# A change to a kernel

A Trainium2 kernel in Tile for eight cores. Each change is traced through the code before it is run; then its result is given, and at the end why.

## The inputs

From the reference program:

~~~python
D_MODEL = 1024
BATCH = 1
SEQ = 512
DEPTH = 1
CHUNK = 64
MIX_A_WIDTH = D_MODEL // 2
MIX_B_WIDTH = D_MODEL - MIX_A_WIDTH
A_GROUPS = 8
A_GROUP_DIM = MIX_A_WIDTH // A_GROUPS
A_BLOCK = 128
B_HEADS = 8
B_HEAD_DIM = MIX_B_WIDTH // B_HEADS
B_LEFT_CHUNKS = 8
B_BAND = (B_LEFT_CHUNKS + 1) * CHUNK
REL_CLIP = 128
PEER_HEADS = 8
PEER_NKEYS = 128
PEER_EXPERTS = PEER_NKEYS * PEER_NKEYS
PEER_QDIM = 256
PEER_HALF = PEER_QDIM // 2
PEER_TOPK = 16
PEER_TOKEN_BLOCK = 128
IN_COLS = 2 * MIX_A_WIDTH + 3 * MIX_B_WIDTH
EPS = 1e-6
NEG_INF = -1e30
kernel_name = "hybrid_gmlp_chunkattn_peer_block"
_drawn_inputs = setup_float32
def setup_float32(seed: int = 0) -> dict:
    key = jax.random.key(0)
    ks = jax.random.split(key, 16)
    f32 = jnp.float32
    nrm = lambda k, shape, sc: jax.random.normal(k, shape, f32) * sc
    return {
        "x": nrm(ks[0], (BATCH, SEQ, D_MODEL), 1.0),
        "ln_mix_g": 1.0 + nrm(ks[1], (DEPTH, D_MODEL), 0.02),
        "w_in": nrm(ks[2], (DEPTH, D_MODEL, IN_COLS), D_MODEL ** -0.5),
        "gmlp_norm_g": 1.0 + nrm(ks[3], (DEPTH, MIX_A_WIDTH), 0.02),
        "gmlp_w_s": nrm(ks[4], (DEPTH, A_GROUPS, A_BLOCK, A_BLOCK), A_BLOCK ** -0.5),
        "gmlp_b_s": 1.0 + nrm(ks[5], (DEPTH, A_GROUPS, A_BLOCK), 0.1),
        "q_norm_g": 1.0 + nrm(ks[6], (DEPTH, B_HEAD_DIM), 0.02),
        "k_norm_g": 1.0 + nrm(ks[7], (DEPTH, B_HEAD_DIM), 0.02),
        "rel_bias": nrm(ks[8], (DEPTH, B_HEADS, 2 * REL_CLIP + 1), 0.1),
        "w_out": nrm(ks[9], (DEPTH, D_MODEL, D_MODEL), D_MODEL ** -0.5),
        "ln_ffn_g": 1.0 + nrm(ks[10], (DEPTH, D_MODEL), 0.02),
        "peer_w_query": nrm(ks[11], (DEPTH, D_MODEL, PEER_HEADS * PEER_QDIM), D_MODEL ** -0.5),
        "peer_sub_keys": nrm(ks[12], (DEPTH, PEER_HEADS, 2, PEER_NKEYS, PEER_HALF), PEER_HALF ** -0.5),
        "peer_u": nrm(ks[13], (DEPTH, PEER_EXPERTS, D_MODEL), D_MODEL ** -0.5),
        "peer_v": nrm(ks[14], (DEPTH, PEER_EXPERTS, D_MODEL), 0.1),
    }
def setup_float32(seed=0):
    import zlib
    import numpy as np
    out = dict(_drawn_inputs(seed))
    spreads = {}
    factors = {'ln_mix_g': 3.742,
     'gmlp_norm_g': 23.152,
     'q_norm_g': 8.0,
     'k_norm_g': 8.0,
     'rel_bias': 23.138,
     'ln_ffn_g': 64.0,
     'gmlp_b_s': 3.573}
    for name, (base, spread) in spreads.items():
        noise = np.random.default_rng([zlib.crc32(name.encode()), seed]).standard_normal(out[name].shape)
        drawn = base * np.exp(spread * noise) if base else spread * noise
        out[name] = __import__('jax').numpy.asarray(drawn.astype(out[name].dtype))
    for name, factor in factors.items():
        out[name] = (out[name] * factor).astype(out[name].dtype)
    return out
def setup_inputs():
    return {k: jnp.asarray(v).astype(jnp.bfloat16) for k, v in setup_float32(0).items()}
~~~

## The kernel

This version passes the check below.

~~~python
import collections
import contextlib
import concourse.bass as bass
from concourse import mybir
F32 = mybir.dt.float32
BF = mybir.dt.bfloat16
FR = mybir.dt.float32r
FH = mybir.dt.float16
U32 = mybir.dt.uint32
I32 = mybir.dt.int32
AF = mybir.ActivationFunctionType
ALU = mybir.AluOpType
AX = mybir.AxisListType
ET = mybir.EngineType
GROUPS = [list(range(8))]
EPS = 1e-6
NT = 6
NEG = -1e30
STARTS = [0, 16, 24, 29, 33, 36, 38, 40] + list(range(42, 50))
COUNTS = [16, 8, 5, 4, 3, 2, 2, 2]
def input_shard_spec():
    c = ("core_a", "core_b", "hbm")
    return {
        "gmlp_norm_g": (None, c),
        "gmlp_w_s": (None, c, None, None),
        "gmlp_b_s": (None, c, None),
        "rel_bias": (None, c, None),
        "peer_w_query": (None, None, c),
        "peer_sub_keys": (None, c, None, None, None),
        "peer_u": (None, c, None),
        "peer_v": (None, c, None),
    }
def kernel(tc, ins, outs):
    with tc.manual_schedule(engines={ET.PE, ET.Activation, ET.DVE, ET.SP}):
        _body(tc, ins, outs)
def _body(tc, ins, outs):
    nc = tc.nc
    V, S, P, T, Y = nc.vector, nc.scalar, nc.gpsimd, nc.tensor, nc.sync
    def exchange(out, in_, stream, behind=(), **kw):
        block = nc.cur_bb.bb.instructions
        n = len(block)
        with tc.collective(replica_groups=GROUPS, shared_outs=[out], sems=1, stream=stream) as cc:
            (sem,) = cc.sems
            inc = cc.remote_dma_broadcast_einops(out, in_, remote_sem=sem, **kw)
            cc.wait_inc(sem, inc, acquire=[out])
        for first in behind:
            after(first, next(i for i in block[n:] if i.engine == ET.Pool), "ahead of the exchange on its engine")
        return block[-1]
    def inst(i):
        return i if isinstance(i, mybir.Instruction) else i.ins
    def after(first, then, reason):
        tc.add_manual_dep(inst(then), inst(first).name, mybir.DependencyInfo(mybir.DependencyClass.Sync, mybir.DependencyReason.DATA), reason=reason)
    with contextlib.ExitStack() as st:
        sb = st.enter_context(tc.tile_pool(name="sb", bufs=1))
        tk = st.enter_context(tc.tile_pool(name="tk", bufs=1))
        ps = st.enter_context(tc.tile_pool(name="ps", bufs=1, space=bass.MemoryType.PSUM))
        dr = st.enter_context(tc.tile_pool(name="dr", bufs=1, space=bass.MemoryType.DRAM))
        def psA(shape, dt, name):
            return ps.tile(shape, dt, name=name, tag="A", bufs=2)
        def psB(shape, dt, name):
            return ps.tile(shape, dt, name=name, tag="B", bufs=2)
        def psC(shape, dt, name):
            return ps.tile(shape, dt, name=name, tag="C", bufs=2)
        def psU(shape, dt, name):
            return ps.tile(shape, dt, name=name, tag="U", bufs=2)
        early = contextlib.ExitStack()
        er = early.enter_context(tc.tile_pool(name="early", bufs=1))
        first = contextlib.ExitStack()
        fr = first.enter_context(tc.tile_pool(name="first", bufs=1, side="right"))
        fill = collections.deque()
        def F(engines):
            for e in engines:
                if fill:
                    fill.popleft()(e)
        pid = S.partition_id()
        idb = sb.tile([128, 128], BF, name="idb")
        P.memset(idb[:], 1.0)
        P.affine_select(out=idb[:], in_=idb[:], pattern=[[-1, 128]], compare_op=ALU.is_equal, fill=0.0, base=0, channel_multiplier=1)
        vecs = sb.tile([32, 128], BF, name="vecs")
        V.memset(vecs[:], 0.0)
        Y.dma_start(out=vecs[0:8, :], in_=ins["ln_mix_g"][0].rearrange("(k p) -> k p", p=128))
        x = [er.tile([128, 1024], BF, name="xin", tag="big", bufs=6) for _ in range(4)]
        def load_x(a):
            Y.dma_start(out=x[a][:], in_=ins["x"][0][128 * a:128 * a + 128, :])
        win = fr.tile([128, 8, 5, 64], BF, name="win")
        def load_w(eng, index, j):
            eng.dma_start(
                out=win[:, :, j, :],
                in_=ins["w_in"][0][:, bass.ds(index * 64 + 512 * j, 64)].rearrange("(k p) c -> p k c", p=128),
            )
        for j in range(3):
            load_w(S, pid, j)
        rb = er.tile([1, 257], BF, name="rb")
        Y.dma_start(out=rb[:], in_=ins["rel_bias"][0])
        load_x(0)
        load_x(1)
        dum = sb.tile([1, 8], F32, name="dum")
        V.memset(dum[:], 0.0)
        S.activation(out=dum[:, 0:1], in_=dum[:, 1:2], func=AF.Gelu_apprx_tanh)
        pidy = Y.partition_id()
        load_w(Y, pidy, 3)
        load_w(Y, pidy, 4)
        load_x(2)
        load_x(3)
        wsr = er.tile([128, 128], BF, name="wsr")
        Y.dma_start(out=wsr[:], in_=ins["gmlp_w_s"][0, 0])
        sk = er.tile([128, 2, 128], BF, name="sk")
        gvb = er.tile([128, 64], BF, name="gvb")
        Y.dma_start(out=gvb[:], in_=ins["gmlp_norm_g"][0].partition_broadcast(128))
        UT = sb.tile([128, 16, 8, 128], BF, name="UT")
        for i in range(NT):
            Y.dma_start_transpose(out=UT[:, i], in_=ins["peer_u"][0][128 * i:128 * i + 128, :])
        Y.dma_start(out=sk[:], in_=ins["peer_sub_keys"][0, 0].rearrange("h k d -> k h d"))
        P.dma_start(out=vecs[17:18, 0:64], in_=ins["q_norm_g"][0:1, :])
        P.dma_start(out=vecs[18:19, 0:64], in_=ins["k_norm_g"][0:1, :])
        P.dma_start(out=vecs[8:16, :], in_=ins["ln_ffn_g"][0].rearrange("(k p) -> k p", p=128))
        P.dma_start(out=vecs[16:17, :], in_=ins["gmlp_b_s"][0])
        idf = sb.tile([128, 128], F32, name="idf")
        P.tensor_copy(idf[:], idb[:])
        idr = sb.tile([128, 128], FR, name="idr")
        P.tensor_copy(idr[:], idf[:])
        ones = sb.tile([32, 128], F32, name="ones")
        V.memset(ones[:], 1.0)
        onesb = sb.tile([128, 1], BF, name="onesb")
        V.memset(onesb[:], 1.0)
        pw = sb.tile([128, 8], F32, name="pw")
        V.memset(pw[:], -0.5)
        idz = sb.tile([32, 64], BF, name="idz")
        V.memset(idz[:], 0.0)
        V.tensor_copy(idz[:, 0:32], idb[0:32, 0:32])
        cst = sb.tile([128, 2, 16], BF, name="cst")
        for j in range(16):
            V.memset(cst[:, 0, j:j + 1], float(STARTS[j]))
            V.memset(cst[:, 1, j:j + 1], float(STARTS[j] - (STARTS[j - 1] if j else 0)))
        erow = er.tile([1, 640], BF, name="erow")
        V.memset(erow[:, 639:640], 0.0)
        warm = psA([128, 8, 128], BF, "warm")
        def dummy(n):
            for i in range(n):
                T.transpose(warm[:, i % 8, :], idb[:], idb[:])
        dummy(10)
        def warmup(n):
            w = psU([128, 8, 128], BF, "u_p")
            for i in range(n):
                T.transpose(w[:, i % 8, :], idb[:], idb[:])
        gcol = sb.tile([128, 32], F32, name="gcol")
        gcol_p = psC([128, 8], BF, "gcol_p")
        T.transpose(gcol_p[:], vecs[0:8, :], idb[0:8, 0:8])
        V.tensor_copy(gcol[:, 0:8], gcol_p[:])
        def rsqrt_mean(out, ss, n):
            V.tensor_scalar(out=out, in0=ss, scalar1=1.0 / n, scalar2=EPS, op0=ALU.mult, op1=ALU.add)
            return P.tensor_tensor(out=out, in0=out, in1=pw[0:out.shape[0], 0:out.free_size()], op=ALU.pow)
        wp = fr.tile([128, 8, 5, 64], FR, name="wp")
        for j in range(5):
            P.tensor_copy(wp[:, :, j, :], win[:, :, j, :])
        ssx = er.tile([128, 4], F32, name="ssx")
        rx = er.tile([128, 4], F32, name="rx")
        junk = er.tile([128, 1024], BF, name="junk")
        uvg = er.tile([128, 4, 2, 64], F32, name="uvg")
        qkv = er.tile([128, 4, 3, 64], F32, name="qkv")
        va = er.tile([128, 4, 64], BF, name="va")
        ssv = [er.tile([128, 2], F32, name=f"ssv{h}") for h in range(2)]
        ssvr = [er.tile([128, 8, 2], F32, name=f"ssvr{h}") for h in range(2)]
        xT = [fr.tile([128, 8, 256], FR, name=f"xT{h}") for h in range(2)]
        xts = {}
        def transpose_x(a):
            xts[a] = psB([128, 8, 128], BF, "xt_p")
            for k in range(8):
                T.transpose(xts[a][:, k, :], x[a][:, 128 * k:128 * k + 128], idb[:])
        def evac_x(a):
            h, j = a // 2, a % 2
            pt = xts[a]
            V.tensor_tensor(out=xT[h][:, :, 128 * j:128 * j + 128], in0=pt[:], in1=gcol[:, 0:8].unsqueeze(2).to_broadcast([128, 8, 128]), op=ALU.mult)
        def square_x(a):
            S.activation(out=junk[:], in_=x[a][:], func=AF.Square, accum_out=ssx[:, a:a + 1])
        pps = {}
        def project(a):
            h, j = a // 2, a % 2
            pp = psU([128, 512], F32, "proj_p")
            for k in range(8):
                T.matmul(pp[:, 0:320], lhsT=xT[h][:, k, 128 * j:128 * j + 128], rhs=wp[:, k, :, :].rearrange("p j c -> p (j c)"), start=(k == 0), stop=(k == 7))
            pps[a] = pp
        def proj_act(a):
            h, j = a // 2, a % 2
            S.activation(out=uvg[:, a, :, :].rearrange("p j c -> p (j c)"), in_=pps[a][:, 0:128], func=AF.Gelu_apprx_tanh, scale=rx[:, a:a + 1])
            S.activation(out=junk[:, 0:64], in_=uvg[:, a, 1, :], func=AF.Square, accum_out=ssv[h][:, j:j + 1])
        def proj_dve(a):
            V.tensor_scalar(out=qkv[:, a, :, :].rearrange("p j c -> p (j c)"), in0=pps[a][:, 128:320], scalar1=rx[:, a:a + 1], scalar2=None, op0=ALU.mult)
        V.tensor_copy(erow[:, 0:383], rb[:, 256:257].to_broadcast([1, 383]))
        rev = bass.AP(rb[:].tensor, rb[:, 256:257].offset, [list(rb[:].ap[0]), [-1, 256]])
        V.tensor_copy(erow[:, 383:639], rev)
        escr = dr.tile([1, 640], BF, name="escr")
        P.dma_start(out=escr[:], in_=erow[:])
        biasr = er.tile([128, 512], BF, name="biasr")
        eap = escr[:]
        bias_in = P.dma_start(out=biasr[:], in_=bass.AP(eap.tensor, eap.offset, [[1, 128], [1, 512]]))
        gqk = er.tile([64, 1], F32, name="gqk")
        gm1 = er.tile([128, 1], F32, name="gm1")
        gm2 = er.tile([1, 1], F32, name="gm2")
        wT = er.tile([128, 128], FR, name="wT")
        kyT = er.tile([128, 2, 128], FR, name="kyT")
        gmax = sb.tile([128, 1], F32, name="gmax")
        gsc = er.tile([128, 8], F32, name="gsc")
        ginv = er.tile([128, 1], F32, name="ginv")
        cps = {}
        def consts_a():
            gcol2_p = psC([128, 32], BF, "gcol2_p")
            T.transpose(gcol2_p[:], vecs[:], idb[0:32, 0:32])
            V.tensor_copy(gcol[:, 8:32], gcol2_p[:, 8:32])
            V.tensor_tensor(out=gqk[:], in0=gcol[0:64, 17:18], in1=gcol[0:64, 18:19], op=ALU.mult)
            V.tensor_reduce(out=gm1[:], in_=gcol[:, 8:16], axis=AX.X, op=ALU.max, apply_absolute_value=True)
        def consts_b():
            gm_p = psC([1, 128], F32, "gm_p")
            T.transpose(gm_p[:], gm1[:], idf[:])
            wt_p = psC([128, 128], BF, "wt_p")
            T.transpose(wt_p[:], wsr[:], idb[:])
            V.tensor_reduce(out=gm2[:], in_=gm_p[:], axis=AX.X, op=ALU.max)
            V.tensor_copy(wT[:], wt_p[:])
            V.memset(wT[64:128, 0:64].bitcast(F32), 0.0)
        def consts_d():
            sk_p = psC([128, 2, 128], BF, "sk_p")
            T.transpose(sk_p[:, 0, :], sk[:, 0, :], idb[:])
            T.transpose(sk_p[:, 1, :], sk[:, 1, :], idb[:])
            V.tensor_copy(kyT[:], sk_p[:])
        def consts_c():
            gmx_p = psC([128, 1], F32, "gmx_p")
            T.matmul(gmx_p[:], lhsT=ones[0:1, :], rhs=gm2[:], start=True, stop=True)
            V.tensor_scalar(out=gmax[:], in0=gmx_p[:], scalar1=1e-30, scalar2=None, op0=ALU.max)
            V.reciprocal(ginv[:], gmax[:])
            V.tensor_scalar(out=gsc[:], in0=gcol[:, 8:16], scalar1=ginv[:], scalar2=None, op0=ALU.mult)
        xo = []
        for h in range(2):
            xh = er.tile([32, 1024], BF, name=f"xo{h}")
            for j in range(2):
                Y.dma_start(out=xh[16 * j:16 * j + 16, :], in_=ins["x"][0][bass.ds(pidy * 16 + 128 * (2 * h + j), 16), :])
            xo.append(xh)
        wo = er.tile([128, 8, 1024], BF, name="wo")
        wq = er.tile([128, 8, 256], BF, name="wq")
        def load_wo(pieces, then=None):
            for i, hf in pieces:
                d = Y.dma_start(
                    out=wo[64 * hf:64 * hf + 64, 4 * i:4 * i + 4, :],
                    in_=ins["w_out"][0][512 * hf + 256 * i:512 * hf + 256 * i + 256, :].rearrange("(r p) d -> p r d", p=64),
                )
                if then is not None:
                    after(then, d, "the exchange goes first")
        def load_wq(then):
            d = Y.dma_start(out=wq[:], in_=ins["peer_w_query"][0].rearrange("(k p) c -> p k c", p=128))
            after(then, d, "the exchange goes first")
        U = []
        def load_u(n, then):
            for _ in range(n):
                i = NT + len(U)
                ui = er.tile([128, 1024], BF, name="ui", tag="big", bufs=6)
                d = Y.dma_start(out=ui[:], in_=ins["peer_u"][0][128 * i:128 * i + 128, :])
                after(then, d, "the exchange goes first")
                U.append(ui)
        def ut(i):
            def f(eng):
                u_p = psU([128, 8, 128], BF, "u_p")
                for k in range(8):
                    T.transpose(u_p[:, k, :], U[i - NT][:, 128 * k:128 * k + 128], idb[:])
                if eng == "v":
                    V.tensor_copy(UT[:, i], u_p[:])
                else:
                    S.activation(out=UT[:, i], in_=u_p[:], func=AF.Copy)
            return f
        for i in range(NT, 16):
            fill.append(ut(i))
        kT = er.tile([64, 512], FR, name="kT")
        rq, kn, qT, qkps = {}, {}, {}, {}
        pows = []
        def norm_a(h):
            t0, t1 = 2 * h, 2 * h + 2
            sq = er.tile([128, 2, 2, 64], F32, name="sq", bufs=2)
            V.tensor_tensor(out=sq[:], in0=qkv[:, t0:t1, 0:2, :], in1=qkv[:, t0:t1, 0:2, :], op=ALU.mult)
            r = er.tile([128, 4], F32, name="rqk", bufs=2)
            V.tensor_reduce(out=r[:], in_=sq[:].rearrange("p a j c -> p (a j) c"), axis=AX.X, op=ALU.add)
            pows.append(rsqrt_mean(r[:], r[:], 64.0))
            rq[h] = r[:].rearrange("p (a j) -> p a j", j=2)
            V.tensor_copy(va[:, t0:t1], qkv[:, t0:t1, 2, :])
            qk_p = psB([64, 2, 256], F32, "qk_p")
            for j in range(2):
                T.transpose(qk_p[:, 0, 128 * j:128 * j + 128], qkv[:, t0 + j, 0, :], idf[:])
            qkps[h] = qk_p
        def norm_b(h):
            t0, t1 = 2 * h, 2 * h + 2
            kn[h] = kk = er.tile([128, 2, 64], F32, name="kn", bufs=2)
            V.tensor_tensor(out=kk[:], in0=qkv[:, t0:t1, 1, :], in1=rq[h][:, :, 1].unsqueeze(2).to_broadcast([128, 2, 64]), op=ALU.mult)
        def norm_c(h):
            kk = kn[h]
            for j in range(2):
                T.transpose(qkps[h][:, 1, 128 * j:128 * j + 128], kk[:, j, :], idf[:])
            q = er.tile([64, 256], FR, name="qT", bufs=2)
            V.tensor_scalar(out=q[:], in0=qkps[h][:, 0, :], scalar1=gqk[:], scalar2=0.125, op0=ALU.mult, op1=ALU.mult)
            S.activation(out=kT[:, 256 * h:256 * h + 256], in_=qkps[h][:, 1, :], func=AF.Copy)
            qT[h] = q
        mix = [er.tile([128, 2, 128], F32, name=f"mix{h}") for h in range(2)]
        sps, prs, dens = {}, {}, {}
        def att_s(a):
            h, j = a // 2, a % 2
            n = 128 * (a + 1)
            s_p = psA([128, 512], F32, "s_p")
            T.matmul(s_p[:, 0:n], lhsT=qT[h][:, 128 * j:128 * j + 128], rhs=kT[:, 0:n], start=True, stop=True)
            sps[a] = s_p
        def att_max(a):
            h, j = a // 2, a % 2
            n = 128 * (a + 1)
            ss = er.tile([128, 512], F32, name="ss", bufs=2)
            V.scalar_tensor_tensor(out=ss[:, 0:n], in0=sps[a][:, 0:n], scalar=rq[h][:, j, 0:1], in1=bias[:, 512 - n:512], op0=ALU.mult, op1=ALU.add)
            nmx = er.tile([128, 1], F32, name="nmx", bufs=2)
            den = er.tile([128, 1], F32, name="den", bufs=2)
            V.tensor_reduce(out=nmx[:], in_=ss[:, 0:n], axis=AX.X, op=ALU.max, negate=True)
            pr = er.tile([128, 512], BF, name="pr", bufs=2)
            S.activation(out=pr[:, 0:n], in_=ss[:, 0:n], func=AF.Exp, bias=nmx[:], accum_out=den[:])
            prs[a], dens[a] = pr, den
        def att_t(a):
            pT_p = psB([128, 4, 128], BF, "pT_p")
            for i in range(a + 1):
                T.transpose(pT_p[:, i, :], prs[a][:, 128 * i:128 * i + 128], idb[:])
            pT = er.tile([128, 4, 128], BF, name="pT", bufs=2)
            V.tensor_copy(pT[:, 0:a + 1, :], pT_p[:, 0:a + 1, :])
            rden = er.tile([128, 1], F32, name="rden", bufs=2)
            V.reciprocal(rden[:], dens[a][:])
            prs[a], dens[a] = pT, rden
        def att_o(a):
            h, j = a // 2, a % 2
            o_p = psC([128, 64], F32, "o_p")
            for i in range(a + 1):
                T.matmul(o_p[:], lhsT=prs[a][:, i, :], rhs=va[:, i, :], start=(i == 0), stop=(i == a))
            V.tensor_scalar(out=mix[h][:, j, 64:128], in0=o_p[:], scalar1=dens[a][:], scalar2=None, op0=ALU.mult)
        rvs, vns = {}, {}
        def gate_a(h):
            rv = er.tile([128, 2], F32, name="rv", bufs=2)
            V.tensor_reduce(out=rv[:], in_=ssvr[h][:].rearrange("p r f -> p f r"), axis=AX.X, op=ALU.add)
            rsqrt_mean(rv[:], rv[:], 512.0)
            rvs[h] = rv
        def gate_b(h):
            t0, t1 = 2 * h, 2 * h + 2
            vn = er.tile([128, 2, 64], FR, name="vn", bufs=2)
            for j in range(2):
                V.scalar_tensor_tensor(out=vn[:, j, :], in0=uvg[:, t0 + j, 1, :], scalar=rvs[h][:, j:j + 1], in1=gvb[:], op0=ALU.mult, op1=ALU.mult)
            sp_p = psC([128, 2, 64], F32, "sp_p")
            T.matmul(sp_p[:].rearrange("p a c -> p (a c)"), lhsT=wT[:], rhs=vn[:].rearrange("p a c -> p (a c)"), start=True, stop=True)
            V.scalar_tensor_tensor(out=mix[h][:, :, 0:64], in0=sp_p[:], scalar=gcol[:, 16:17], in1=uvg[:, t0:t1, 0, :], op0=ALU.add, op1=ALU.mult)
        mR = {}
        mixdone = []
        got_m = []
        def mix_t(h):
            m_p = psB([128, 2, 128], F32, "m_p")
            for j in range(2):
                T.transpose(m_p[:, j, :], mix[h][:, j, :], idf[:])
            mT = er.tile([128, 8, 2, 2, 16], BF, name=f"mT{h}")
            m_v = m_p[:].rearrange("p a (s t) -> p s a t", t=16)
            V.tensor_copy(mT[:, :, 0], m_v)
            mixdone.append(V.tensor_tensor(out=mT[:, :, 1], in0=m_v, in1=mT[:, :, 0], op=ALU.subtract))
            m = er.tile([128, 8, 64], BF, name=f"mR{h}")
            got_m.append(exchange(m[:], mT[:].rearrange("p s h a t -> p s (h a t)"), "m", rearrange="R p S f -> S p R f", behind=(bias_in, pows[0])))
            mR[h] = m
        got = []
        x1ps = {}
        x1n = {}
        x1T, xa, xgs, r1s, sqs = {}, {}, {}, {}, {}
        def x1_rest(h):
            x1_e(h)
            yield
            x1_b(h)
            yield
            G(1)
            F("s")
            x1_c(h)
            yield
        def mix_rest(h):
            gate_b(h)
            yield
            att_t(2 * h + 1)
            yield
            att_o(2 * h)
            yield
            att_o(2 * h + 1)
            yield
            mix_t(h)
            yield
        def x1_a(h):
            x1_p = psC([128, 8, 2, 32], F32, "x1_p")
            for r in range(-1, 8):
                for k in range(8):
                    o = x1_p[:, k, :, :].rearrange("p h t -> p (h t)")
                    if r < 0:
                        T.matmul(o, lhsT=xo[h][:, 128 * k:128 * k + 128], rhs=idz[:], start=(k == 0), stop=False)
                    else:
                        m = T.matmul(o, lhsT=wo[:, r, 128 * k:128 * k + 128], rhs=mR[h][:, r, :], start=False, stop=(r == 7 and k == 7))
                    if r == 0 and k == 0:
                        got.append(m)
            x1ps[h] = x1_p
        def x1_e(h):
            x1_p = x1ps[h]
            xl = er.tile([128, 8, 32], F32, name="xl", bufs=2)
            S.activation(out=xl[:], in_=x1_p[:, :, 1, :], func=AF.Copy)
            x1 = er.tile([128, 8, 32], FR, name=f"x1T{h}")
            V.tensor_tensor(out=x1[:], in0=x1_p[:, :, 0, :], in1=xl[:], op=ALU.add)
            x1T[h] = x1
            sqx = er.tile([128, 8, 32], BF, name="sqx", bufs=2)
            S.activation(out=sqx[:], in_=x1[:].bitcast(F32), func=AF.Square)
            xg = er.tile([128, 8, 32], F32, name="xg", bufs=2)
            V.tensor_tensor(out=xg[:], in0=x1[:].bitcast(F32), in1=gsc[:].unsqueeze(2).to_broadcast([128, 8, 32]), op=ALU.mult)
            xgs[h], sqs[h] = xg, sqx
        def x1_n(h):
            x1n[h] = sb.tile([32, 1024], F32, name=f"x1n{h}")
            for dh in range(2):
                n_p = psC([32, 512], F32, "n_p")
                for k in range(4):
                    T.matmul(n_p[:, 128 * k:128 * k + 128], lhsT=x1T[h][:, 4 * dh + k, :], rhs=idr[:], start=True, stop=True)
                S.activation(out=x1n[h][:, 512 * dh:512 * dh + 512], in_=n_p[:], func=AF.Copy)
        def x1_b(h):
            ssx_p = psC([32, 1], F32, "ssx_p")
            for k in range(8):
                T.matmul(ssx_p[:], lhsT=sqs[h][:, k, :], rhs=onesb[:], start=(k == 0), stop=(k == 7))
            r1 = er.tile([32, 1], F32, name="r1", bufs=2)
            rsqrt_mean(r1[:], ssx_p[:], 1024.0)
            r1s[h] = r1
        def x1_c(h):
            dg = er.tile([32, 32], F32, name="dg", bufs=2)
            V.tensor_scalar(out=dg[:], in0=idf[0:32, 0:32], scalar1=r1s[h][:], scalar2=None, op0=ALU.mult)
            r1_p = psC([128, 32], F32, "r1_p")
            T.matmul(r1_p[:], lhsT=ones[:], rhs=dg[:], start=True, stop=True)
            xb = er.tile([128, 8, 32], FH, name=f"xb{h}")
            V.tensor_tensor(out=xb[:], in0=xgs[h][:], in1=r1_p[:].unsqueeze(1).to_broadcast([128, 8, 32]), op=ALU.mult)
            xah = sb.tile([128, 8, 8, 32], FH, name=f"xa{h}")
            exchange(xah[:].rearrange("p r k t -> p r (k t)"), xb[:].rearrange("p k t -> p (k t)"), "x", repeat="R p f -> S p R f", behind=(bias_in, pows[0]))
            xa[h] = xah
        sc = {}
        qlast = []
        def query(h):
            qq_p = psA([128, 2, 256], F32, "qq_p")
            for hf in range(2):
                for k in range(8):
                    m = T.matmul(qq_p[:, hf, :], lhsT=wq[:, k, 128 * hf:128 * hf + 128], rhs=xa[h][:, :, k, :].rearrange("p r (a t) -> p a r t", a=2), start=(k == 0), stop=(k == 7))
            got.append(m)
            qq = er.tile([128, 2, 256], FR, name="qq", bufs=2)
            V.tensor_scalar(out=qq[:], in0=qq_p[:], scalar1=gmax[:], scalar2=None, op0=ALU.mult)
            return qq
        def scores(h, qq):
            sch = sb.tile([128, 2, 2, 128], F32, name=f"sc{h}")
            sc_p = psC([128, 2, 2, 128], F32, "sc_p")
            for j in range(2):
                for hf in range(2):
                    m = T.matmul(sc_p[:, j, hf, :], lhsT=qq[:, hf, 128 * j:128 * j + 128], rhs=kyT[:, hf, :], start=True, stop=True)
            S.activation(out=sch[:], in_=sc_p[:], func=AF.Copy)
            sc[h] = sch
            qlast.append(m)
        hT = [sb.tile([128, 16, 2, 128], BF, name=f"hT{h}") for h in range(2)]
        H = collections.deque()
        hp = [None]
        def h_unit(h, i):
            def f():
                if i % 2 == 0:
                    hp[0] = psA([128, 2, 256], F32, "h_p")
                for k in range(8):
                    T.matmul(hp[0][:, i % 2, :], lhsT=UT[:, i, k, :], rhs=xa[h][:, :, k, :].rearrange("p r (a t) -> p a r t", a=2), start=(k == 0), stop=(k == 7))
                if i % 2 == 1:
                    S.activation(out=hT[h][:, i - 1:i + 1].rearrange("p i a t -> p i (a t)"), in_=hp[0][:], func=AF.Gelu_apprx_tanh, scale=gmax[:])
            return f
        for h in range(2):
            for i in range(16):
                H.append((h, i, h_unit(h, i)))
        done_u = [16 - len(fill)]
        def G(n=1):
            for _ in range(min(n, len(H))):
                h, i, f = H.popleft()
                while fill and 16 - len(fill) <= i:
                    F("s")
                f()
        tks, sls = {}, {}
        def topk_a(h):
            v16 = tk.tile([128, 2, 2, 16], F32, name="v16", bufs=2)
            ix = tk.tile([128, 2, 16, 2], U32, name="ix", bufs=2)
            rows = [(a, hf) for a in range(2) for hf in range(2)]
            tmps = {}
            for step in range(5):
                for a, hf in rows:
                    row = sc[h][:, a, hf, :]
                    if step == 0:
                        V.max(v16[:, a, hf, 0:8], row)
                        yield
                    elif step == 1:
                        tmps[a, hf] = tk.tile([128, 128], F32, name="tmp", bufs=4)
                        V.match_replace(tmps[a, hf][:], v16[:, a, hf, 0:8], row, -3.0e38)
                        yield
                    elif step == 2:
                        V.max(v16[:, a, hf, 8:16], tmps[a, hf][:])
                        yield
                    elif step == 3:
                        V.max_index(ix[:, hf, 0:8, a], v16[:, a, hf, 0:8], row)
                        yield
                    else:
                        V.max_index(ix[:, hf, 8:16, a], v16[:, a, hf, 8:16], tmps[a, hf][:])
                        yield
            tks[h] = (v16, ix)
        def topk_b(h):
            v16, ix = tks[h]
            cand = tk.tile([128, 2, 50], F32, name="cand", bufs=2)
            for j, n in enumerate(COUNTS):
                V.tensor_tensor(out=cand[:, :, STARTS[j]:STARTS[j] + n], in0=v16[:, :, 1, 0:n], in1=v16[:, :, 0, j:j + 1].to_broadcast([128, 2, n]), op=ALU.add)
                yield
            V.tensor_tensor(out=cand[:, :, 42:50], in0=v16[:, :, 0, 8:16], in1=v16[:, :, 1, 0:1].to_broadcast([128, 2, 8]), op=ALU.add)
            yield
            best = tk.tile([128, 2, 16], F32, name="best", bufs=2)
            pos = tk.tile([128, 16, 2], U32, name="pos", bufs=2)
            tmp = tk.tile([128, 2, 50], F32, name="tmpc", bufs=2)
            for a in range(2):
                V.max(best[:, a, 0:8], cand[:, a, :])
                yield
            ixb = tk.tile([128, 2, 16, 2], BF, name="ixb", bufs=2)
            V.tensor_copy(ixb[:], ix[:])
            yield
            for a in range(2):
                V.match_replace(tmp[:, a, :], best[:, a, 0:8], cand[:, a, :], -3.0e38)
                yield
            di0 = tk.tile([128, 16, 2], BF, name="di0", bufs=2)
            V.tensor_copy(di0[:, 0:1, :], ixb[:, 0, 0:1, :])
            yield
            for a in range(2):
                V.max(best[:, a, 8:16], tmp[:, a, :])
                yield
            V.tensor_tensor(out=di0[:, 1:16, :], in0=ixb[:, 0, 1:16, :], in1=ixb[:, 0, 0:15, :], op=ALU.subtract)
            yield
            for a in range(2):
                V.max_index(pos[:, 0:8, a], best[:, a, 0:8], cand[:, a, :])
                yield
                V.max_index(pos[:, 8:16, a], best[:, a, 8:16], tmp[:, a, :])
                yield
            ee = tk.tile([128, 2, 16], F32, name="ee", bufs=2)
            V.tensor_tensor(out=ee[:], in0=best[:], in1=best[:, :, 0:1].to_broadcast([128, 2, 16]), op=ALU.subtract)
            yield
            tks[h] = (ixb, di0, pos, ee)
        def softmax_exp(h):
            ee = tks[h][3]
            S.activation(out=ee[:], in_=ee[:], func=AF.Tanh, scale=0.5)
        def topk_c(h):
            ixb, di0, pos, th = tks[h]
            ee = tk.tile([128, 2, 16], F32, name="ee2", bufs=2)
            V.tensor_scalar(out=ee[:], in0=th[:], scalar1=-1.0, scalar2=1.0, op0=ALU.mult, op1=ALU.add)
            yield
            V.reciprocal(ee[:], ee[:])
            yield
            V.scalar_tensor_tensor(out=ee[:], in0=th[:], scalar=1.0, in1=ee[:], op0=ALU.add, op1=ALU.mult)
            yield
            posb = tk.tile([128, 32], BF, name="posb", bufs=2)
            V.tensor_copy(posb[:], pos[:].rearrange("p k a -> p (k a)"))
            yield
            slot = tk.tile([128, 3, 2, 16], BF, name="slot", bufs=2)
            ge = tk.tile([128, 16, 32], BF, name="ge", bufs=1)
            V.tensor_tensor(out=ge[:], in0=posb[:].unsqueeze(1).to_broadcast([128, 16, 32]), in1=cs[:, 0], op=ALU.is_ge)
            yield
            m12 = tk.tile([128, 16, 2, 32], BF, name="m12", bufs=1)
            V.tensor_tensor(out=m12[:, :, 1, :], in0=ge[:], in1=cs[:, 1], op=ALU.mult)
            yield
            V.tensor_tensor(out=m12[:, :, 0, :].rearrange("p j (k a) -> p j k a", a=2), in0=ge[:].rearrange("p j (k a) -> p j k a", a=2), in1=di0[:].unsqueeze(2).to_broadcast([128, 16, 16, 2]), op=ALU.mult)
            yield
            for w in (8, 4, 2, 1):
                V.tensor_tensor(out=m12[:, 0:w], in0=m12[:, 0:w], in1=m12[:, w:2 * w], op=ALU.add)
                yield
            k2 = tk.tile([128, 32], BF, name="k2", bufs=2)
            V.tensor_tensor(out=k2[:], in0=posb[:], in1=m12[:, 0, 1], op=ALU.subtract)
            yield
            V.tensor_copy(slot[:, 0].rearrange("p a k -> p k a"), m12[:, 0, 0].rearrange("p (k a) -> p k a", a=2))
            yield
            m3 = tk.tile([128, 16, 32], BF, name="m3", bufs=1)
            m3v = m3[:].rearrange("p j (k a) -> p j k a", a=2)
            V.tensor_tensor(out=m3v, in0=k2[:].rearrange("p (k a) -> p k a", a=2).unsqueeze(1).to_broadcast([128, 16, 16, 2]), in1=iot[:, 0:16, 0:2].unsqueeze(2).to_broadcast([128, 16, 16, 2]), op=ALU.is_equal)
            yield
            es = tk.tile([128, 2], F32, name="es", bufs=2)
            V.tensor_reduce(out=es[:], in_=ee[:], axis=AX.X, op=ALU.add)
            yield
            V.tensor_tensor(out=m3v, in0=m3v, in1=ixb[:, 1].unsqueeze(2).to_broadcast([128, 16, 16, 2]), op=ALU.mult)
            yield
            V.reciprocal(es[:], es[:])
            yield
            for w in (8, 4, 2, 1):
                V.tensor_tensor(out=m3[:, 0:w], in0=m3[:, 0:w], in1=m3[:, w:2 * w], op=ALU.add)
                yield
                if w == 8:
                    V.tensor_tensor(out=slot[:, 2], in0=ee[:], in1=es[:].unsqueeze(2).to_broadcast([128, 2, 16]), op=ALU.mult)
                    yield
            V.tensor_copy(slot[:, 1].rearrange("p a k -> p k a"), m3[:, 0].rearrange("p (k a) -> p k a", a=2))
            yield
            sls[h] = slot
        srecv = {}
        def slots(h):
            slot = sls[h]
            ssend = tk.tile([16, 3, 8, 2, 16], BF, name="ssend", bufs=1)
            sp = psB([16, 3, 2, 128], BF, "slot_p")
            for q in range(3):
                for a in range(2):
                    T.transpose(sp[:, q, a, :], slot[:, q, a, :], idb[:])
            for q in range(3):
                V.tensor_copy(ssend[:, q], sp[:, q].rearrange("p a (s t) -> p s a t", t=16))
            sr = tk.tile([128, 3, 32], BF, name=f"srecv{h}")
            exchange(sr[:], ssend[:].rearrange("k q s a t -> k q (s a t)"), "s", rearrange="R k q (S t) -> S (R k) q t", behind=(mixdone[0],))
            srecv[h] = sr
        wrs, cr = {}, {}
        def w_prep(h):
            i1 = tk.tile([128, 32], I32, name="i1", bufs=2)
            V.tensor_copy(i1[:], srecv[h][:, 0, :])
            yield
            lo = tk.tile([128, 32], I32, name="lo", bufs=2)
            V.tensor_scalar(out=lo[:], in0=i1[:], scalar1=15, scalar2=None, op0=ALU.bitwise_and)
            yield
            hi = tk.tile([128, 32], I32, name="hi", bufs=2)
            V.tensor_scalar(out=hi[:], in0=i1[:], scalar1=4, scalar2=None, op0=ALU.logical_shift_right)
            yield
            lohi = tk.tile([128, 2, 32], BF, name="lohi", bufs=2)
            V.tensor_copy(lohi[:, 0], lo[:])
            yield
            V.tensor_copy(lohi[:, 1], hi[:])
            yield
            Rr = lt.tile([128, 16, 4, 8], BF, name="Rr", bufs=2)
            V.tensor_tensor(out=Rr[:], in0=lohi[:, 0].rearrange("p (g t) -> p g t", t=8).unsqueeze(1).to_broadcast([128, 16, 4, 8]), in1=iot[:, 0:16, :].unsqueeze(2).to_broadcast([128, 16, 4, 8]), op=ALU.is_equal)
            yield
            Cg = lt.tile([128, 8, 4, 8], BF, name="Cg", bufs=2)
            V.tensor_tensor(out=Cg[:], in0=lohi[:, 1].rearrange("p (g t) -> p g t", t=8).unsqueeze(1).to_broadcast([128, 8, 4, 8]), in1=iot[:, 0:8, :].unsqueeze(2).to_broadcast([128, 8, 4, 8]), op=ALU.is_equal)
            yield
            V.tensor_tensor(out=Cg[:], in0=Cg[:], in1=srecv[h][:, 2, :].rearrange("p (g t) -> p g t", t=8).unsqueeze(1).to_broadcast([128, 8, 4, 8]), op=ALU.mult)
            yield
            cr[h] = (Cg, Rr)
        ws_t = {}
        ab = {}
        def w_onehots(h, g):
            Cg, Rr = cr[h]
            A = lt.tile([128, 8, 16, 8], BF, name="A", bufs=3)
            Bm = lt.tile([128, 128, 8], BF, name="Bm", bufs=3)
            V.tensor_tensor(out=Bm[:], in0=srecv[h][:, 1, 8 * g:8 * g + 8].unsqueeze(1).to_broadcast([128, 128, 8]), in1=iot[:], op=ALU.is_equal)
            yield
            V.tensor_tensor(out=A[:], in0=Cg[:, :, g, :].unsqueeze(2).to_broadcast([128, 8, 16, 8]), in1=Rr[:, :, g, :].unsqueeze(1).to_broadcast([128, 8, 16, 8]), op=ALU.mult)
            ab[h, g] = (A, Bm)
            yield
        def w_mm(h, g):
            a = 2 * h + g // 2
            if g % 2 == 0:
                ws_t[a] = lt.tile([128, 8, 16, 16], BF, name="ws", bufs=2)
                wrs[a] = lt.tile([128, 8, 16, 16], BF, name="wr", bufs=4)
            A, Bm = ab[h, g]
            Av = A[:].rearrange("p c r t -> p (c r) t")
            for hh in range(2):
                w_p = psB([128, 4, 128], F32, "w_p")
                for t in range(4):
                    T.matmul(w_p[:, t, :], lhsT=Bm[:, :, 4 * hh + t], rhs=Av[:, :, 4 * hh + t], start=True, stop=True)
                o = 8 * (g % 2) + 4 * hh
                S.activation(out=ws_t[a][:].rearrange("p c i t -> p (c i) t")[:, :, o:o + 4], in_=w_p[:].rearrange("p t i -> p i t"), func=AF.Copy)
            if g % 2 == 1:
                exchange(wrs[a][:].rearrange("p c i t -> p c (i t)"), ws_t[a][:].rearrange("p c i t -> p c (i t)"), "w", rearrange="R p S f -> S p R f")
        def weight(a):
            h, j = a // 2, a % 2
            for i4 in range(4):
                hv = hT[h][:, 4 * i4:4 * i4 + 4, j, :].rearrange("p i (r t) -> p i r t", t=16)
                V.tensor_tensor(out=hv, in0=hv, in1=wrs[a][:, :, 4 * i4:4 * i4 + 4, :].rearrange("p r i t -> p i r t"), op=ALU.mult)
        def weave(*gens):
            gens = list(gens)
            while gens:
                for g in list(gens):
                    if next(g, None) is None and g.gi_frame is None:
                        gens.remove(g)
        def chain(*gens):
            for g in gens:
                yield from g
        transpose_x(0)
        evac_x(0)
        dummy(8)
        transpose_x(1)
        evac_x(1)
        square_x(0)
        square_x(1)
        rsqrt_mean(rx[:, 0:2], ssx[:, 0:2], 1024.0)
        square_x(2)
        consts_a()
        dummy(10)
        transpose_x(2)
        project(0)
        evac_x(2)
        project(1)
        proj_act(0)
        proj_dve(0)
        transpose_x(3)
        proj_act(1)
        S.activation(out=dum[:, 2:3], in_=uvg[0:1, 1, 0, 0:1], func=AF.Exp)
        proj_dve(1)
        norm_a(0)
        load_wo([(0, 0)])
        got_n = exchange(ssvr[0][:], ssv[0][:], "n", repeat="R p f -> S p R f", behind=(bias_in, pows[0]))
        load_wo([(0, 1), (1, 0), (1, 1)], got_n)
        consts_b()
        evac_x(3)
        warmup(13)
        flip = er.tile([128, 128], BF, name="flip")
        P.memset(flip[:], 1.0)
        P.affine_select(out=flip[:], in_=flip[:], pattern=[[1, 128]], compare_op=ALU.is_equal, fill=0.0, base=-127, channel_multiplier=1)
        bias_p = psA([128, 512], F32, "bias_p")
        T.matmul(bias_p[:], lhsT=flip[:], rhs=biasr[:], start=True, stop=True)
        bias = er.tile([128, 512], BF, name="bias")
        S.activation(out=bias[:], in_=bias_p[:], func=AF.Copy)
        warmup(6)
        norm_b(0)
        norm_c(0)
        warmup(8)
        V.memset(bias[0:64, 448:512], NEG)
        att_s(0)
        att_s(1)
        warmup(14)
        att_max(0)
        att_max(1)
        square_x(3)
        att_t(0)
        consts_c()
        warmup(5)
        att_t(1)
        att_o(0)
        gate_a(0)
        att_o(1)
        rsqrt_mean(rx[:, 2:4], ssx[:, 2:4], 1024.0)
        project(2)
        gate_b(0)
        mix_t(0)
        load_wq(got_m[0])
        project(3)
        proj_act(2)
        proj_act(3)
        S.activation(out=dum[:, 2:3], in_=uvg[0:1, 3, 0, 0:1], func=AF.Exp)
        proj_dve(2)
        proj_dve(3)
        norm_a(1)
        got_n = exchange(ssvr[1][:], ssv[1][:], "n", repeat="R p f -> S p R f", behind=(pows[1], mixdone[0]))
        load_u(3, got_n)
        first.close()
        vp = st.enter_context(tc.tile_pool(name="vp", bufs=1, side="right", reuse_waits="tile"))
        consts_d()
        norm_b(1)
        warmup(4)
        x1_a(0)
        x1_e(0)
        norm_c(1)
        x1_b(0)
        att_s(2)
        att_s(3)
        x1_c(0)
        x1_n(0)
        F("s")
        att_max(2)
        gate_a(1)
        att_max(3)
        S.activation(out=dum[:, 4:5], in_=dens[3][0:1, :], func=AF.Gelu_apprx_tanh)
        att_t(2)
        F("s")
        warmup(8)
        qq0 = query(0)
        load_u(7, got[1])
        G(1)
        scores(0, qq0)
        weave(topk_a(0), mix_rest(1))
        VV = vp.tile([128, 16, 1024], BF, name="VV")
        vd = []
        def load_v():
            for i in range(16):
                d = Y.dma_start(out=VV[:, i, :], in_=ins["peer_v"][0][128 * i:128 * i + 128, :])
                after(qlast[1] if i < 3 else vd[i - 3], d, "the second half's queries come first, then three loads in flight")
                vd.append(d)
        io_i = sb.tile([128, 128], I32, name="io_i")
        late = P.iota(io_i[:], pattern=[[1, 128]], base=0, channel_multiplier=0)
        after(mixdone[1], late, "off the first part's way")
        iot = sb.tile([128, 128, 8], BF, name="iot")
        P.tensor_copy(iot[:], io_i[:].unsqueeze(2).to_broadcast([128, 128, 8]))
        cs = sb.tile([128, 2, 16, 32], BF, name="cs")
        late = P.tensor_copy(cs[:], cst[:].unsqueeze(3).to_broadcast([128, 2, 16, 32]))
        after(mixdone[1], late, "off the first part's way")
        G(1)
        F("s")
        G(1)
        F("s")
        weave(topk_b(0))
        softmax_exp(0)
        x1_a(1)
        F("s")
        tc0 = topk_c(0)
        for _ in range(6):
            next(tc0)
        weave(x1_rest(1), tc0)
        for _ in range(4):
            G(1)
            F("s")
        slots(0)
        x1_n(1)
        qq1 = query(1)
        G(1)
        scores(1, qq1)
        load_v()
        early.close()
        lt = st.enter_context(tc.tile_pool(name="late", bufs=1, reuse_waits="tile"))
        weave(w_prep(0))
        G(4)
        weave(topk_a(1), chain(*[w_onehots(0, g) for g in range(4)]))
        for g in range(4):
            w_mm(0, g)
            G(1)
        weave(topk_b(1))
        softmax_exp(1)
        weave(topk_c(1))
        G(7)
        slots(1)
        weight(0)
        G(3)
        weave(w_prep(1))
        for g in range(4):
            weave(w_onehots(1, g))
            G(1)
            w_mm(1, g)
        sel = sb.tile([128, 3, 16], BF, name="sel")
        V.memset(sel[:], 0.0)
        with nc.allow_low_precision(reason="sum of one-hots"):
            V.tensor_reduce(out=sel[:, 1, :], in_=idb[:].rearrange("p (r t) -> p t r", t=16), axis=AX.X, op=ALU.add)
        G(len(H))
        def v_block(a, c, n):
            h, j = a // 2, a % 2
            y_p = psA([128, 512], F32, "y_p")
            for i in range(16):
                T.matmul(y_p[:, 0:n], lhsT=hT[h][:, i, j, :], rhs=VV[:, i, c:c + n], start=(i == 0), stop=(i == 15))
            ys = lt.tile([128, 512], BF, name="ys", bufs=2)
            S.activation(out=ys[:, 0:n], in_=y_p[:, 0:n], func=AF.Copy)
            yr = lt.tile([128, 512], BF, name="yr", bufs=2)
            exchange(yr[:, 0:n], ys[:, 0:n], "y", rearrange="R (S t) f -> S (R t) f")
            return yr
        def finish(a, c, n, yr):
            h, j = a // 2, a % 2
            o_p = psC([32, 512], F32, "fin_p")
            T.matmul(o_p[:, 0:n], lhsT=sel[:, 1 - j:3 - j, :].rearrange("p z t -> p (z t)"), rhs=yr[:, 0:n], start=True, stop=True)
            ob = lt.tile([32, 512], BF, name="ob", bufs=2)
            V.tensor_tensor(out=ob[:, 0:n], in0=o_p[:, 0:n], in1=x1n[h][:, c:c + n], op=ALU.add)
            of = lt.tile([128, 512], BF, name="of", bufs=2)
            exchange(of[:, 0:n], ob[16 * j:16 * j + 16, 0:n], "o", repeat="R p f -> S (R p) f")
            Y.dma_start(out=outs[0][0][128 * a:128 * a + 128, c:c + n], in_=of[:, 0:n])
        prev = None
        blocks = [(a, 512 * dh, 512) for a in range(4) for dh in range(2)][:-1] + [(3, 512, 256), (3, 768, 256)]
        for a, c, n in blocks:
            yr = v_block(a, c, n)
            if c == 0 and a < 3:
                weight(a + 1)
            if prev:
                finish(*prev)
            prev = (a, c, n, yr)
        finish(*prev)
~~~

## The check

Each version is built for the chip and then run in the instruction-level simulator with its race detector on. The run must end, and the outputs must be finite and agree with the reference within bounds. A version can fail by a data race, a semaphore race, a deadlock, NaN or inf, wrong values, a read of memory that it has not written, or a refusal by the build. The simulator fills memory that was never written with NaN and refuses most reads of bytes that still belong to an earlier tile. Tile gives a tile its slot at its first write; tiles of one tag take their slots in the order in which the code first writes them, while other ready work may be reordered; a deadlock over slots is found when the kernel is built.

## Change 1, to the kernel above

~~~diff
--- before.py
+++ after.py
@@ -296,7 +296,7 @@
             S.activation(out=kT[:, 256 * h:256 * h + 256], in_=qkps[h][:, 1, :], func=AF.Copy)
             qT[h] = q
         mix = [er.tile([128, 2, 128], F32, name=f"mix{h}") for h in range(2)]
-        sps, prs, dens = {}, {}, {}
+        sps, prs, dens, maxes = {}, {}, {}, []
         def att_s(a):
             h, j = a // 2, a % 2
             n = 128 * (a + 1)
@@ -310,7 +310,7 @@
             V.scalar_tensor_tensor(out=ss[:, 0:n], in0=sps[a][:, 0:n], scalar=rq[h][:, j, 0:1], in1=bias[:, 512 - n:512], op0=ALU.mult, op1=ALU.add)
             nmx = er.tile([128, 1], F32, name="nmx", bufs=2)
             den = er.tile([128, 1], F32, name="den", bufs=2)
-            V.tensor_reduce(out=nmx[:], in_=ss[:, 0:n], axis=AX.X, op=ALU.max, negate=True)
+            maxes.append(V.tensor_reduce(out=nmx[:], in_=ss[:, 0:n], axis=AX.X, op=ALU.max, negate=True))
             pr = er.tile([128, 512], BF, name="pr", bufs=2)
             S.activation(out=pr[:, 0:n], in_=ss[:, 0:n], func=AF.Exp, bias=nmx[:], accum_out=den[:])
             prs[a], dens[a] = pr, den
@@ -340,6 +340,10 @@
             vn = er.tile([128, 2, 64], FR, name="vn", bufs=2)
             for j in range(2):
                 V.scalar_tensor_tensor(out=vn[:, j, :], in0=uvg[:, t0 + j, 1, :], scalar=rvs[h][:, j:j + 1], in1=gvb[:], op0=ALU.mult, op1=ALU.mult)
+            vns[h] = vn
+        def gate_c(h):
+            t0, t1 = 2 * h, 2 * h + 2
+            vn = vns[h]
             sp_p = psC([128, 2, 64], F32, "sp_p")
             T.matmul(sp_p[:].rearrange("p a c -> p (a c)"), lhsT=wT[:], rhs=vn[:].rearrange("p a c -> p (a c)"), start=True, stop=True)
             V.scalar_tensor_tensor(out=mix[h][:, :, 0:64], in0=sp_p[:], scalar=gcol[:, 16:17], in1=uvg[:, t0:t1, 0, :], op0=ALU.add, op1=ALU.mult)
@@ -363,23 +367,13 @@
         x1T, xa, xgs, r1s, sqs = {}, {}, {}, {}, {}
         def x1_rest(h):
             x1_e(h)
+            G(1)
             yield
             x1_b(h)
             yield
+            F("s")
             G(1)
-            F("s")
             x1_c(h)
-            yield
-        def mix_rest(h):
-            gate_b(h)
-            yield
-            att_t(2 * h + 1)
-            yield
-            att_o(2 * h)
-            yield
-            att_o(2 * h + 1)
-            yield
-            mix_t(h)
             yield
         def x1_a(h):
             x1_p = psC([128, 8, 2, 32], F32, "x1_p")
@@ -615,10 +609,10 @@
             yield
             V.tensor_copy(lohi[:, 1], hi[:])
             yield
-            Rr = lt.tile([128, 16, 4, 8], BF, name="Rr", bufs=2)
+            Rr = tk.tile([128, 16, 4, 8], BF, name="Rr", bufs=1)
             V.tensor_tensor(out=Rr[:], in0=lohi[:, 0].rearrange("p (g t) -> p g t", t=8).unsqueeze(1).to_broadcast([128, 16, 4, 8]), in1=iot[:, 0:16, :].unsqueeze(2).to_broadcast([128, 16, 4, 8]), op=ALU.is_equal)
             yield
-            Cg = lt.tile([128, 8, 4, 8], BF, name="Cg", bufs=2)
+            Cg = tk.tile([128, 8, 4, 8], BF, name="Cg", bufs=1)
             V.tensor_tensor(out=Cg[:], in0=lohi[:, 1].rearrange("p (g t) -> p g t", t=8).unsqueeze(1).to_broadcast([128, 8, 4, 8]), in1=iot[:, 0:8, :].unsqueeze(2).to_broadcast([128, 8, 4, 8]), op=ALU.is_equal)
             yield
             V.tensor_tensor(out=Cg[:], in0=Cg[:], in1=srecv[h][:, 2, :].rearrange("p (g t) -> p g t", t=8).unsqueeze(1).to_broadcast([128, 8, 4, 8]), op=ALU.mult)
@@ -678,6 +672,7 @@
         transpose_x(2)
         project(0)
         evac_x(2)
+        consts_b()
         project(1)
         proj_act(0)
         proj_dve(0)
@@ -688,10 +683,8 @@
         norm_a(0)
         load_wo([(0, 0)])
         got_n = exchange(ssvr[0][:], ssv[0][:], "n", repeat="R p f -> S p R f", behind=(bias_in, pows[0]))
-        load_wo([(0, 1), (1, 0), (1, 1)], got_n)
-        consts_b()
         evac_x(3)
-        warmup(13)
+        warmup(14)
         flip = er.tile([128, 128], BF, name="flip")
         P.memset(flip[:], 1.0)
         P.affine_select(out=flip[:], in_=flip[:], pattern=[[1, 128]], compare_op=ALU.is_equal, fill=0.0, base=-127, channel_multiplier=1)
@@ -708,6 +701,7 @@
         att_s(1)
         warmup(14)
         att_max(0)
+        load_wo([(0, 1), (1, 0), (1, 1)], maxes[0])
         att_max(1)
         square_x(3)
         att_t(0)
@@ -720,6 +714,7 @@
         rsqrt_mean(rx[:, 2:4], ssx[:, 2:4], 1024.0)
         project(2)
         gate_b(0)
+        gate_c(0)
         mix_t(0)
         load_wq(got_m[0])
         project(3)
@@ -749,14 +744,22 @@
         gate_a(1)
         att_max(3)
         S.activation(out=dum[:, 4:5], in_=dens[3][0:1, :], func=AF.Gelu_apprx_tanh)
-        att_t(2)
-        F("s")
-        warmup(8)
+        gate_b(1)
+        warmup(10)
         qq0 = query(0)
         load_u(7, got[1])
+        att_t(2)
+        att_t(3)
+        gate_c(1)
         G(1)
         scores(0, qq0)
-        weave(topk_a(0), mix_rest(1))
+        att_o(2)
+        att_o(3)
+        G(1)
+        mix_t(1)
+        weave(topk_a(0))
+        F("s")
+        G(1)
         VV = vp.tile([128, 16, 1024], BF, name="VV")
         vd = []
         def load_v():
@@ -772,35 +775,41 @@
         cs = sb.tile([128, 2, 16, 32], BF, name="cs")
         late = P.tensor_copy(cs[:], cst[:].unsqueeze(3).to_broadcast([128, 2, 16, 32]))
         after(mixdone[1], late, "off the first part's way")
-        G(1)
-        F("s")
-        G(1)
-        F("s")
+        F("s")
+        G(1)
         weave(topk_b(0))
         softmax_exp(0)
         x1_a(1)
-        F("s")
         tc0 = topk_c(0)
-        for _ in range(6):
+        for _ in range(4):
             next(tc0)
         weave(x1_rest(1), tc0)
-        for _ in range(4):
-            G(1)
-            F("s")
+        F("s")
+        G(1)
+        F("s")
+        G(1)
+        F("s")
+        qq1 = query(1)
+        G(1)
+        F("s")
+        scores(1, qq1)
+        G(1)
         slots(0)
-        x1_n(1)
-        qq1 = query(1)
-        G(1)
-        scores(1, qq1)
+        F("s")
+        G(1)
+        F("s")
+        G(1)
+        F("s")
         load_v()
         early.close()
         lt = st.enter_context(tc.tile_pool(name="late", bufs=1, reuse_waits="tile"))
         weave(w_prep(0))
-        G(4)
+        G(2)
         weave(topk_a(1), chain(*[w_onehots(0, g) for g in range(4)]))
         for g in range(4):
             w_mm(0, g)
             G(1)
+        x1_n(1)
         weave(topk_b(1))
         softmax_exp(1)
         weave(topk_c(1))
~~~

### Trace

1. Hunks in order.
- `maxes` list, filled by the DVE `tensor_reduce` in `att_max`.
- `gate_b` split. `gate_c` takes `vns[h]`, psC `sp_p`, writes `mix[h]`.
- `x1_rest` gains a `G(1)` and swaps F/G. `mix_rest` is removed.
- `Rr`, `Cg` move from `lt` bufs=2 to `tk` bufs=1.
- `consts_b()` runs before `project(1)`: two psC tiles.
- Three `load_wo` pieces wait on `maxes[0]`. `warmup(14)`.
- First-half `gate_c(0)` added.
- Second-half attention is unrolled around `query(0)` and `scores(0)`.
- Fills and units are re-spread. `slots(0)` goes after `scores(1)`. `x1_n(1)` goes after `early.close()`.

2. New names. `vns` exists in `rvs, vns = {}, {}`, and `gate_b` stores it before each `gate_c`. `maxes[0]` is appended by `att_max(0)`, the line just above its use. `inst()` unwraps it as it does `mixdone`. Call check for removed `mix_rest(1)`: gate_b, att_t(3), att_o(2), att_o(3) and mix_t(1) all remain. `mixdone[1]` is appended by `mix_t(1)`, before the iota's `after(mixdone[1], late, ...)`. Nothing is undefined.

3. Does `load_wo` behind `maxes[0]` block SP? `att_max(0)` needs `sps[0]`, `rq[0]` and `bias`. `biasr` arrives by `P.dma_start`, and q and k come from projections whose loads precede it on SP or stand on ScalarE's queue. The next printed SP load is `load_wq`, behind `got_m[0]`. No input of `att_max(0)` is loaded behind the blocked DMA. `wo` is first read in `x1_a(0)`, much later. Which queue the exchange helper uses for data is not printed, though `behind` names its Pool instruction. No cycle among the printed lines.

4. `consts_b` earlier: `gm1` is written in `consts_a`, `wsr` by an SP load before the transposes of `peer_u`, `idf` by Pool at the start. `gm_p` and `wt_p` fill both psC slots; DVE drains both, and neither drain needs a later PE instruction. Sound. `gm2` still precedes `consts_c`.

5. Second-half attention. `att_t(2)`, then `att_t(3)`: two psB tiles, each drained by `tensor_copy`; `pT` and `rden` have bufs=2, and the earlier pair was consumed by `att_o(0)` and `att_o(1)`. `dens[3][0:1, :]` is read by the Gelu dummy before `att_t(3)` rebinds it. `gate_b(1)` follows `gate_a(1)`. `gate_c(1)` takes one psC, drained by DVE into `mix[1]`; then `sc_p`, drained by ScalarE; then `o_p` twice. `mix_t(1)` comes after both column halves of `mix[1]` are written. Complete.

6. psA with two slots, where `h_p` stays open between an even and an odd unit. Units run: i=0 after `query(0)`, 1 before `mix_t(1)`, 2 after `weave(topk_a(0))`, 3 before `topk_b(0)`, 4 and 5 in `x1_rest(1)`, 6 and 7 before `query(1)`, 8 then 9 around `scores(1)`, 10 and 11 before `load_v`, 12 and 13 by `G(2)`, then 14, 15, (1,0), (1,1) in the `w_mm` loop. Later come 7 units (2..8), 3 (9..11), and four (12..15). At most one `h_p` is open with one other psA tile, so no slot waits on itself. `hT[0]` is finished before `weight(0)`.

7. Fills: ten. One after `x1_n(0)`; 2 after `topk_a(0)`; 3 before `topk_b(0)`; 4 in `x1_rest`; 5, 6, 7 before `query(1)`; 8 after it; 9 and 10 after `slots(0)`; the last F finds none. All end before `early.close()`, so no late fill reads `ui`. Unit 10 needs `UT[:, 10]`: nine fills give 16-1=15 > 10.
`big` has six slots: x takes four, U0..U2 follow (U2 over x0). U3..U5 take x1..x3, U6..U9 wait on fills 0..3. Fill 1 needs only U1, already loaded, so SP's wait ends. `got[1]` remains `query(0)`, since `x1_a(0)` appended first.

8. `Rr`/`Cg` with one buffer: `w_prep(1)` writes after all `w_onehots(0, g)`, writer and readers both DVE, and Tile adds the waits. `iot` is ready before `w_prep(0)`.

9. Space: `tk` grows by 1024+512=1536. With 32-byte padding, in bytes.
- sb: UT 32768, hT 16384, x1n 8192, xa 8192, sc 4096, iot and cs 4096, the rest 3104: 76832.
- tk: 13888+1536=15424.
- early: through `xo` 29760, wo 16384 (46144), wq 4096, kT 2048, mix 2048, `sq` through `rden`/`rv` 13632 (67968), vn, mT, mR, xl 7168 (75136), x1T 2048 (77184), remainder 9792: 86976.
- right side: VV 32768.

Total 212000. The Trainium skill's SBUF page leaves about 208 KiB, about 212,800 bytes. It fits by about 800 bytes, on this count.

10. The moved `x1_n(1)` reads `x1T[1]`, an `er` tile, after `early.close()` and after `lt` tiles are written. Do those overwrite it? `lt` now holds A 6144, Bm 6144, ws 8192, wr 16384, and ys, yr, ob, of 8192: 45056 bytes from early's base. By the sum above, in order of tile() calls, `x1T1` lies beyond 75136; in first-write order it is also late, behind big, wo and the exchange buffers. The late tiles therefore end inside `wo`. The right pool does not reach it either, by step 9.

11. Could the close itself produce a cycle? If a late tile waited on every early tile, Bm would wait for `x1T1`'s release, which depends on `x1_n(1)`, which stands on PE behind `w_mm(0, g)` that reads Bm: a build deadlock. `reuse_waits="tile"` on `late` points to waits on overlapped tiles only, and `x1T1` is not one. Whether the builder rejects a use after its pool closes is not printed. PSUM for `n_p`: two psC tiles, drained by ScalarE into `x1n1`, read only by `finish` for a=2, 3.

12. `slots(0)` follows `weave(x1_rest(1), tc0)`, which drains `topk_c(0)` and sets `sls[0]`. Four `next(tc0)` steps rather than six only shift DVE order. The exchanges are the same set with the same streams, in identical order on all cores.

13. Weighing: the riskiest access is the read of `x1T[1]` past `early.close()`. It is closed by the 45056-byte extent of `late` and by `reuse_waits="tile"`. Next is the narrow margin of about 800 bytes. If the close does bite, a slot deadlock at build is the first failure. Everything else closes. The forecast leans to a pass.

Verdict before the run: it passes the check (chance of passing: 60 in 100).

### Result

The version deadlocked.

~~~text
concourse.bass_interp.DeadlockException: Deadlock detected!
Core 0, ins I-1290, BassTilePoolBoundary (release boundary of pool early) from kernel.py::804 deadlocked waiting for instruction I-1468, InstMatmult from kernel.py::407 to complete in instruction I-1290
Core 0, ins I-1290, BassTilePoolBoundary (release boundary of pool early) from kernel.py::804 deadlocked waiting for instruction I-1470, InstMatmult from kernel.py::407 to complete in instruction I-1290
Core 0, ins I-1290, BassTilePoolBoundary (release boundary of pool early) fr
~~~

## Trying a fix

The `release boundary of pool early`, I-1290, comes from line 804, `early.close()`. It waits for I-1468 and I-1470 from line 407, the `T.matmul` in `x1_n`, which reads `x1T[h]`, an `er` tile. The change moved `x1_n(1)` below the close, so the boundary waits for reads issued after it. On PE those reads stand behind `w_mm(0, g)`, whose `Bm` and `A` come from `late` and likely need the boundary; step 11 named this cycle but dismissed it through `reuse_waits="tile"`. The message is cut in its third line. A repair can issue every reader of `er` tiles before the close. Placing `x1_n(1)` directly before `early.close()` keeps it behind `scores(1)` and `slots(0)`. A recount finds no other `er` reader below: the tenth fill ends above it, and units read `UT` and `xa`.

~~~diff
--- before.py
+++ after.py
@@ -802,4 +802,5 @@
         F("s")
         load_v()
+        x1_n(1)
         early.close()
         lt = st.enter_context(tc.tile_pool(name="late", bufs=1, reuse_waits="tile"))
@@ -810,5 +811,4 @@
             w_mm(0, g)
             G(1)
-        x1_n(1)
         weave(topk_b(1))
         softmax_exp(1)
~~~

The matmuls of line 407 now precede the boundary and depend only on `x1T[1]`, `idr` and the two psC slots, which ScalarE drains. `x1n1` stays an `sb` tile, so the space total is unchanged. The first version reached simulation, so the build accepted its slots and space. What remains is a second fault hidden behind the deadlock, among the moved loads, fills or single-buffered `Rr` and `Cg`; none shows on recount, so a pass is likely. Chance of passing: 90 in 100.

The patched version passed the check.

The run confirms that issuing `x1_n(1)` before the close removes the deadlock; the patched version was not run on a chip. "The first version reached simulation" is false: the build stopped while ordering instructions. The patch cures the fault and gives up one move, `x1_n(1)` behind the `w_mm(0, g)` loop. Just before `load_v()` looks equally possible, untested.

## Why change 1 failed

The deciding rule comes from the message: the boundary of a closed pool waits also for reads of its tiles that the code makes after the close. Before the change the same call was safe because it stood ahead of `early.close()`, with the other reads of `er` tiles. The edge back from the matmuls to the boundary is not named in the message, so the path through PE's program order stays likely.

On a chip. The build stops while the instructions are being ordered, so no program exists and nothing reaches a chip.

The trace in hindsight. Step 11 went wrong. It drew the cycle and then dismissed it because "`reuse_waits="tile"` on `late` points to waits on overlapped tiles only". That meaning was read off the argument's name; no printed line states it, and the message shows one release boundary for the whole pool.

Step 10's 45056 bytes recounts correctly, but an address overlap does not decide the case. Step 13 repeats the mistake by taking that extent as what closes the risk, though it does rank a build deadlock as the first failure if the close bites.

The sign was in the code: in the kernel before the change, every read of an `er` tile comes before `early.close()`, and `x1_n(1)` was the only one moved past it. The patched version puts it back ahead of the close and passes with the rest of the change in place. The unit and fill counts of steps 6 and 7 and the `tk` sum of step 9 (13888 before the growth) hold on recount.

To carry over. When a change moves a call past a pool's `close()`, list every tile of that pool it still reads, and see whether in-order work ahead of it on its engine needs tiles of a pool opened after that close. Disjoint tile addresses do not settle it when the later pool lies on the closed pool's bytes, since the pool's release boundary waits for the late reader.
